# A change to a kernel

A Trainium2 kernel in raw Bass. Each change is traced through the code before it is run; then its result is given, and at the end why.

## The inputs

From the reference program:

~~~python
D_MODEL = 2048
BATCH = 1
SEQ = 256
DEPTH = 2
DEC_BATCH = 8
DEC_SEQ = 1
PAST_LEN = 2048
PAGE_SIZE = 128
N_EVEN = (DEPTH + 1) // 2
N_ODD = DEPTH // 2
EPS = 1e-6
NEG_INF = -1e30
A_HEADS = 16
A_KV_HEADS = 4
A_GROUP = A_HEADS // A_KV_HEADS
HEAD_DIM = 64
A_WIDTH = A_HEADS * HEAD_DIM
A_KV_WIDTH = A_KV_HEADS * HEAD_DIM
WINDOW = 128
SWA_BLOCK = 128
ROPE_THETA = 10000.0
CONV_DIM = D_MODEL // 2
CONV_W = 3
GLA_HEADS = 4
GLA_WIDTH = D_MODEL // 2
GLA_DV = GLA_WIDTH // GLA_HEADS
GLA_DK = GLA_DV // 2
GLA_K_WIDTH = GLA_HEADS * GLA_DK
GLA_RANK = 16
GLA_TAU = 16.0
GLA_CHUNK = 64
POOL_DIM = D_MODEL // 2
POOL_WINDOWS = (2, 4, 8, 16)
POOL_GROUPS = 4
POOL_GDIM = POOL_DIM // POOL_GROUPS
POOL_BUF = 15
D_FF = -(-8 * D_MODEL // (3 * 256)) * 256
EVEN_IN = A_WIDTH + 2 * A_KV_WIDTH + 3 * CONV_DIM
EVEN_OUT = A_WIDTH + CONV_DIM
ODD_IN = 2 * GLA_K_WIDTH + 2 * GLA_WIDTH + GLA_RANK + POOL_DIM
ODD_OUT = GLA_WIDTH + POOL_DIM
~~~

The reference program's inputs, by name, type and shape:

~~~text
x_prompt: float32 [1, 256, 2048]
x_sample: float32 [8, 1, 2048]
cache_swa_k: float32 [1, 8, 128, 4, 64]
cache_swa_v: float32 [1, 8, 128, 4, 64]
state_conv: float32 [1, 8, 2, 1024]
state_gla: float32 [1, 8, 4, 128, 256]
state_pool: float32 [1, 8, 15, 1024]
norm_mix: float32 [2, 2048]
norm_ffn: float32 [2, 2048]
w_in_even: float32 [1, 2048, 4608]
w_out_even: float32 [1, 2048, 2048]
q_norm: float32 [1, 64]
k_norm: float32 [1, 64]
attn_sinks: float32 [1, 16]
conv_w: float32 [1, 3, 1024]
w_in_odd: float32 [1, 2048, 4112]
w_out_odd: float32 [1, 2048, 2048]
w_alpha_up: float32 [1, 16, 512]
b_alpha: float32 [1, 512]
gla_out_norm: float32 [1, 256]
w_pool: float32 [1, 4, 256, 256]
pool_scale: float32 [1, 1024]
w_gate: float32 [2, 2048, 5632]
w_up: float32 [2, 2048, 5632]
w_down: float32 [2, 5632, 2048]
~~~

## The kernel

This version passes the check below. Parts that the changes do not touch are left out, as marked.

~~~python
from contextlib import ExitStack
import numpy as np
import concourse.bass as bass
from concourse import mybir
F32 = mybir.dt.float32
F32R = mybir.dt.float32r
BF16 = mybir.dt.bfloat16
I32 = mybir.dt.int32
ALU = mybir.AluOpType
ACT = mybir.ActivationFunctionType
AX = mybir.AxisListType.X
P = 128
D = 2048
TP, NB = 256, 8
# ... lines 15 to 18 left out
HD, NH, NKV, GRP = 64, 16, 4, 4
PAST = 2048
EPS = 1e-6
GH, GDK, GDV = 4, 128, 256
# ... lines 23 to 26 left out
COLS = 512
# ... lines 28 to 36 left out
GU_ITERS = FF // COLS
# ... lines 38 to 48 left out
G_ODD = G_DN0 + 4
G_OUT_O = G_ODD + 9
G_FFN1 = G_OUT_O + 4
G_DN1 = G_FFN1 + 2 * GU_ITERS
V_MIX, V_FFN, V_CONV, V_PSC, V_BAL, V_GLA, V_Q, V_K = 0, 32, 64, 88, 96, 100, 102, 104
NVEC = 106
C_ID, C_BLK, C_TRI, C_CNT = 0, 128, 256, 384
C_ROW = C_CNT + 4 * 16
C_PART = C_ROW + NB
C_SPLIT = C_PART + 4
C_KEEP = C_SPLIT + 2
C_COS, C_SIN, C_MASK = C_KEEP, C_KEEP + T, C_KEEP + 2 * T
C_HALF = C_MASK + 2 * P
C_ALL = C_HALF + P
QR = 32
OUT_E_ORDER = (4, 5, 6, 0, 1, 2, 3, 7)
ATTN_UNITS = (3, 4, 5, 6)
OUT_O_ORDER = (4, 5, 6, 7, 0, 1, 2, 3)
ZR = 3072
ODD_COLS = (0, None, 512, 1024, 1536, 3088, 3600, 2048, 2560)
ODD_FIRST = (0, None, 10, 18, 26, 34, 42, 50, 58)
ODD_STEPS = tuple(range(8)) + tuple(range(10, 66))
def constants():
    c = np.zeros((P, C_ALL), np.float32)
    r = np.arange(P)
    c[:, C_ID:C_ID + P] = np.eye(P)
    c[:, C_BLK:C_BLK + P] = (r[:, None] // 32) == (r[None, :] // 32)
    half = HD // 2
    inv = np.power(10000.0, -np.arange(half) / half).astype(np.float32)
    pos = np.concatenate([np.arange(TP), np.full(NB, PAST)]).astype(np.float32)
    ang = (pos[None, :] * inv[r % half][:, None]).astype(np.float32)
    c[:, C_COS:C_COS + T] = np.cos(ang)
    c[:, C_SIN:C_SIN + T] = np.sin(ang)
    c[:, C_HALF:C_HALF + P] = (r[:, None] // 32 % 2) == (r[None, :] // HD)
    k = np.arange(P)
    c[:, C_MASK:C_MASK + P] = np.where(k[None, :] >= r[:, None], 0.0, -1e30)
    c[:, C_MASK + P:C_MASK + 2 * P] = np.where(k[None, :] <= r[:, None], 0.0, -1e30)
    c[:, C_TRI:C_TRI + P] = r[:, None] <= r[None, :]
    c[:, C_ROW:C_ROW + NB] = (r[:, None] % NB) == np.arange(NB)[None, :]
    part = r // NB % 4
    c[:, C_PART] = np.choose(part, (1.0, -1.0, 1.0, 0.0))
    c[:, C_PART + 1] = part == 1
    c[:, C_PART + 2] = np.choose(part, (1.0, 1.0, -1.0, 0.0))
    c[:, C_PART + 3] = part == 2
    c[:, C_SPLIT] = np.where(r % 32 < 16, 1.0, -1.0)
    c[:, C_SPLIT + 1] = r % 32 >= 16
    for g, w in enumerate(WIN):
        c[:, C_CNT + 16 * g:C_CNT + 16 * g + 16] = np.float32(1.0) / np.minimum(w, np.arange(16) + 1).astype(np.float32)
    return c
def vectors(a):
    rows = [a[n].reshape(-1, P) for n in ("norm_mix", "norm_ffn", "conv_w", "pool_scale", "b_alpha", "gla_out_norm")]
# ... lines 100 to 106 stand in the diff
DEC_OUT = 54
POOL_AT = (45, 48, 49, 52, 54, 55, 57, 58)
MEAN_AT = (43, 46, 53, 56)
LOAD_AT = {22: (10,), 24: (11,), 26: (14,), 36: (12,), 37: (13,), 38: (4, 5), 39: (6, 7), 40: (8,), 41: (9,), 42: (15,)}
def pairs_before(s):
    return sum(at < s for at in DEC_AT)
def decoder_step(nc, a, o):
    (y_all, o_kv, o_kold, o_vold, o_conv, o_gp, o_gs, o_pp, o_ps) = o
    w_even, w_out_e = a["w_in_even"][0], a["w_out_even"][0]
    w_odd, w_out_o = a["w_in_odd"][0], a["w_out_odd"][0]
    ctx = ExitStack()
    with ctx:
        def sem(name):
            return ctx.enter_context(nc.semaphore(name))
        used = {}
        def put(name, shape, at, dt=F32):
            size = 1
            for s in shape[1:]:
                size *= s
            size *= 2 if dt == BF16 else 4
            used[name] = (at, at + size)
            return nc.alloc_sbuf_tensor_at(name, shape, dt, offset=at)
        def after(name):
            return (used[name][1] + 31) // 32 * 32
        x = put("x", [P, KC, T], 1024)
        xh_t = put("xh", [P, KC // 2, PAIR], after("x"), F32R)
        xl_t = put("xl", [P, KC // 2, PAIR], after("xh"), F32R)
        xh, xl = ([z[:, c // 2, (c % 2) * T:(c % 2 + 1) * T] for c in range(KC)] for z in (xh_t, xl_t))
        raw = put("raw", [P, RING, 2 * COLS], after("xl"))
        whi = put("whi", [P, RING, 2 * COLS], after("raw"), F32R)
        wlo = put("wlo", [P, RING, 2 * COLS], after("whi"), F32R)
        hh_t = put("hh", [P, FC // 2, PAIR], after("wlo"), F32R)
        hl_t = put("hl", [P, FC // 2, PAIR], after("hh"), F32R)
        hh, hl = (z[:, :, 0:2 * T].rearrange("p a (b t) -> p a b t", b=2) for z in (hh_t, hl_t))
        sqs = put("sqs", [P, 2, 4, T], after("hl"))
        acc4, sq4 = sqs[:, 0, :, :], sqs[:, 1, :, :]
        gbuf = put("gbuf", [P, 4, T], after("sqs"))
        ubuf = put("ubuf", [P, 4, T], after("gbuf"))
        rstd = put("rstd", [P, T], after("ubuf"))
        seed = put("seed", [P, T], after("rstd"))
        ones = put("ones", [P, P], after("seed"))
        cst = put("cst", [P, C_KEEP], after("ones"))
        vec = put("vec", [P, NVEC], after("cst"))
        eps = put("eps", [P, 1], after("vec"))
        small = put("small", [P, 64], after("eps"))
        small_a = put("small_a", [P, 1], after("small"))
        soft = put("soft", [P, 2, 6, 8], after("small_a"))
        assert after("soft") <= 229344, after("soft")
        ident = cst[:, C_ID:C_ID + P]
        blk = cst[:, C_BLK:C_BLK + P]
        ya, yb = used["hh"][0], used["hl"][0]
# ... lines 158 to 189 left out
        vtok = put("vtok", [P, 2, 1024], ya, F32R)
        vtokl = put("vtokl", [P, 2, 1024], after("vtok"), F32R)
        assert after("vtokl") <= reg_a
# ... lines 193 to 203 left out
        v3 = put("v3", [P, GDV], after("vf"), F32R)
# ... lines 205 to 216 left out
        oT = [z.rearrange("p c t -> p (c t)")[:, 2 * GDV * (h % 2):2 * GDV * (h % 2 + 1)]
              for h, z in enumerate((ubuf[:, :, :], ubuf[:, :, :], sq4, sq4))]
        dS = put("dS", [P, GDV], reg_b)
        osum, oroot, ovar = small[:, 32:41], small[:, 42:51], small[:, 52:61]
        k2t = put("k2t", [P, 2, 512], reg_b, F32R)
        k2tl = put("k2tl", [P, 2, 512], yb, F32R)
        attl = put("attl", [P, 8, P], after("k2tl"), F32R)
        assert after("attl") <= yb + 4 * PAIR * 4
        atth = put("atth", [P, 8, P], used["gbuf"][0], F32R)
        st = put("st", [P, 2, 2, 256], after("k2t"))
        attS = put("attS", [P, 8, P], after("st"))
        wpool = put("wpool", [P, 8, 256], after("k2t"))
        sgl_a = put("sgl", [P, 4, 2, 256], after("attS"))
        sgl_b = put("sgl_b", [P, 2, 2, 256], used["k2t"][0])
        assert after("sgl_b") <= after("k2t")
# ... lines 232 to 246 left out
        sqj = put("sqj", [P, GDV], after("wuph"))
# ... lines 248 to 251 left out
        ps = ctx.enter_context(nc.psum_tensor("ps", [P, 8, 512], F32))
# ... lines 253 to 337 left out
        vt_ok = sem("vt_ok")
        dl_ps = sem("dl_ps")
        vl_ok = sem("vl_ok")
# ... lines 341 to 398 left out
        def pieces(buf, n):
            slot = buf[:, n % RING, :]
            return [slot] if n else [slot[:, k * COLS:(k + 1) * COLS] for k in range(2)]
# ... lines 402 to 410 left out
        def split_hi(act, n, i=None, step=0, up=None):
# ... lines 412 to 422 left out
            for k, (dst, src) in enumerate(zip(pieces(whi, n), pieces(raw, n))):
                if n == 0 and k == 1:
                    act.wait_ge(raw_head, 16)
                ins = act.activation(dst, src, ACT.Copy)
            ins.then_inc(hi_done, 1)
        def split_lo(dve, n, i=None, step=0):
# ... lines 429 to 431 left out
            for dst, src, hi in zip(pieces(wlo, n), pieces(raw, n), pieces(whi, n)):
                ins = dve.tensor_tensor(dst, src, hi.bitcast(F32), ALU.subtract)
# ... lines 434 to 436 left out
        def _(sp):
            def load(n, w, row, col, i=None, step=0, up=None):
                p = P if up is None else HD
                src = [w[r:r + 2 * p, :].rearrange("(k p) n -> p k n", p=p)[:, :, bass.ds(col, COLS)] for r in (row, up or row)]
# ... lines 441 to 446 left out
            def load_x(p):
                cs = slice(2 * p, 2 * p + 2)
                sp.dma_start(x[:, cs, :], a["x_chunks"][:, cs, :]).then_inc(d_x[p], 16)
            load_x(0)
            sp.dma_start(raw[:, 0, COLS:2 * COLS], w_even[P:2 * P, 0:COLS]).then_inc(raw_head, 16)
            for g in range(3):
                for j in range(IN_UNITS):
# ... lines 454 to 456 left out
                    if g or j:
                        load(U_EVEN + IN_UNITS * g + j, w_even, 2 * P * j, COLS * g)
# ... lines 459 to 463 left out
            with sp.Fori(0, 2, 1) as i:
                for g, base in enumerate((2560, 3584, 1536)):
                    col = sp.snap(i * COLS + base)
                    for j in range(IN_UNITS):
                        load(n0 + IN_UNITS * g + j, w_even, 2 * P * j, col, i=i, step=3 * IN_UNITS)
            with sp.Fori(0, 2, 1) as i:
                for h in range(2):
                    col = i * (2 * COLS) + COLS * h
                    for j in range(IN_UNITS):
# ... lines 473 to 478 left out
                        load(n, w_out_e, lower, col if lower else (i * 2 + h) * COLS, i=i, step=2 * IN_UNITS, up=lower + 4 * HD)
            def ffn(layer, n_gu, n_dn):
                with sp.Fori(0, GU_ITERS, 1) as i:
                    col = sp.snap(i * COLS)
                    for h, w in enumerate((a["w_gate"][layer], a["w_up"][layer])):
                        for j in range(IN_UNITS):
                            load(n_gu + IN_UNITS * h + j, w, 2 * P * j, col, i=i, step=2 * IN_UNITS)
                with sp.Fori(0, 2, 1) as i:
                    for h in range(2):
                        col = i * (2 * COLS) + COLS * h
# ... lines 489 to 499 left out
            with sp.Fori(0, 2, 1) as i:
                for h in range(2):
                    col = i * (2 * COLS) + COLS * h
                    for j in range(IN_UNITS):
                        row = 2 * P * OUT_O_ORDER[j]
                        load(U_OUT_O + IN_UNITS * h + j, w_out_o, row, col if row else (i * 2 + h) * COLS, i=i, step=2 * IN_UNITS)
# ... lines 506 to 511 left out
        def _(pe):
# ... lines 513 to 515 left out
            def unit(n, yhi, ylo, k0, bank, first, last, i=None, step=0, taken=None, single=False, inside=None):
# ... lines 517 to 519 left out
                def hi_part(t):
                    for m, r in enumerate((yhi, ylo)):
                        for kk in range(2):
                            c = kk * COLS + t * P
                            pe.matmul(ps[:, bank + t, 0:T], whi[:, s, c:c + P], r[k0 + kk],
                                      start=first and kk == 0 and m == 0, stop=False)
                def lo_part(t):
                    for kk in range(2):
                        c = kk * COLS + t * P
# ... lines 529 to 574 left out
            def scores(i):
# ... lines 576 to 583 left out
                for at, (p, m) in enumerate((p, m) for p in ps_ for m in range(2)):
                    for a in range(2):
                        for j in range(NKV):
                            rows = slice(32 * j, 32 * (j + 1))
                            mm = pe.matmul(ps[:, 4 + j, at * nk:(at + 1) * nk], qk[rows, 4 * a + 2 * p + m, q * P:(q + 1) * P],
                                           qk[rows, 8 + a, 0:nk], start=a == 0, stop=a == 1)
# ... lines 590 to 602 left out
            def attend(i):
                pe.wait_ge(pT_ok, 2 * i + 2)
                for h in range(2):
                    cs = slice(2 * P * h, 2 * P * (h + 1))
                    for k in range(2):
                        for j in range(2):
                            kv = 2 * h + j
                            mm = pe.matmul(ps[HD * j:HD * (j + 1), 4 + k if i == 0 else 4, cs],
# ... lines 611 to 643 left out
            for u in range(EVEN_GROUPS * IN_UNITS):
# ... lines 645 to 651 left out
                for q, n in enumerate((2, 2, 1)):
# ... lines 653 to 716 left out
                        if q == 0 and j == 0:
                            pe.wait_ge(hid_done, hid - 1)
                        if q == 0 and j == 20:
                            pe.wait_ge(hid_done, hid)
                        unit(U2 + DN_UNITS * q + j, hh_c, hl_c, 2 * j, 4 * (q % 2), j == 0, j == DN_UNITS - 1,
                             single=layer == 1 and q == 3)
            out_proj(U_OUT_E, G_OUT_E, OUT_E_ORDER, 3 * EVEN_GROUPS, True)
            ffn(0, U_FFN0, G_FFN0, 1)
            def gate_rank():
                pe.wait_ge(evac_g, G_ODD + 2)
                pe.wait_ge(wu_ok, 2)
                pe.wait_ge(z_ok, 1)
                for h in range(GH):
                    pe.matmul(ps[:, 4 + h, 0:T], wuph[:, h * P:(h + 1) * P], z2[:, :], start=True, stop=False)
                    mm = pe.matmul(ps[:, 4 + h, 0:T], wupl[:, h * P:(h + 1) * P], z2[:, :], start=False, stop=True)
                mm.then_inc(gk_ps, 1)
            def rank():
                pe.wait_ge(wu_ok, 1)
                pe.wait_ge(evac_g, G_ODD)
                for c in range(KC):
                    rows = slice(32 * (c % 4), 32 * (c % 4 + 1))
                    mm = pe.matmul(ps[rows, 7, 0:T], wr[:, c, :, :].rearrange("p a r -> p (a r)"), x[:, c, :], start=c < 4, stop=c >= KC - 4)
                mm.then_inc(gk_ps, 1)
            def att():
                pe.wait_ge(kd_ok, 1)
                pe.wait_ge(zb_ok, 1)
                for h in range(GH):
                    for q in range(2):
                        at, cs = 2 * (h % 2) + q, slice(q * P, (q + 1) * P)
                        mm = pe.matmul(ps[:, 4 + h // 2, at * P:(at + 1) * P], sq4[:, h, cs], qg[:, h, cs], start=True, stop=True)
                mm.then_inc(att_ps, 1)
            def k2_T():
                pe.wait_ge(k2_ok, 1)
                pe.wait_ge(att_ok, 1)
                for q in range(2):
                    for h in range(GH):
                        pe.transpose(ps[:, 5 + q, h * P:(h + 1) * P], ubuf[:, h, q * P:(q + 1) * P], ident)
                pe.wait_ge(kpad_ok, 1)
                pe.transpose(ps[:, 7, 0:P], kpad[:, :, :, :].rearrange("p h r b -> p (h r b)"), ident).then_inc(k2t_ps, 1)
            def v_T(half):
                pe.wait_ge(evac_g, G_ODD + 4 + half)
                pe.wait_ge(k2t_ok, 1)
                pe.wait_ge(k2l_ok, 1)
                if half:
                    pe.wait_ge(st_ok, 2)
                    pe.wait_ge(go_ok, 2)
                    pe.wait_ge(lo3_ok, 1)
                    pe.wait_ge(vpad_ok, 2)
                    for e in range(2):
                        pe.transpose(ps[:, 7, e * P:(e + 1) * P], vpad[:, e, :, :, :].rearrange("p h r b -> p (h r b)"), ident)
                for q in range(2):
                    for t in range(4):
# ... lines 769 to 782 stand in the diff
                pe.wait_ge(st_ok, h + 1)
                pe.wait_ge(att_ok, 1)
                if h >= 2:
                    pe.wait_ge(go_ok, h - 1)
                if h == 1:
                    pe.wait_ge(lo3_ok, 1)
                if h == 3:
                    pe.wait_ge(v3_ok, 1)
                out = ps[:, 7 if h % 2 else 4, :]
# ... lines 792 to 798 stand in the diff
            def dec_outer(i):
                pe.wait_ge(kdg, 2 * i + 2)
                if i == 0:
                    pe.wait_ge(v3_ok, 1)
                    pe.wait_ge(st_ok, 4)
                    pe.wait_ge(go_ok, 4)
                else:
                    pe.wait_ge(sg_ok, 4 * i)
                mixed = sum(at < DEC_AT[i] for at in POOL_AT)
                if mixed:
                    pe.wait_ge(pml, mixed)
                for k in range(2):
                    for h in range(GH):
                        rows = slice(QR * h, QR * (h + 1))
                        mm = pe.matmul(ps[:, 4 + h, k * GDV:(k + 1) * GDV], kdiag[rows, 2 * i + k, :], v3[rows, :], start=True, stop=True)
                mm.then_inc(kv_o, 1)
            def dec_out(b):
                if b == 0:
                    pe.wait_ge(sg_ok, 2 * NB)
                for h in range(GH):
                    mm = pe.matmul(ps[32 * h:32 * h + NB, 7, 0:GDV], qz[:, h, NB * b:NB * (b + 1)], sgl(2 * b + h // 2)[:, h % 2, :],
                                   start=b == 0, stop=b == NB - 1)
                mm.then_inc(so_ps, 1)
            def pool_mix(c):
                g, m = divmod(c, 2)
                pe.wait_ge(dmix_ok, g + 1)
                pe.wait_ge(d_wp, 16)
                pe.wait_ge(sg_ok, 4 * pairs_before(POOL_AT[c]) - 2)
                if c:
                    pe.wait_ge(pml, c)
                for k in range(2):
                    mm = pe.matmul(ps[:, 4, 0:T], wpool[:, 2 * g + k, m * P:(m + 1) * P], dmix[g % 2][:, k, :],
                                   start=k == 0, stop=k == 1)
                mm.then_inc(pm_ps, 1)
            def out_T(half):
                pe.wait_ge(dg_ok, half + 1)
                if half:
                    pe.wait_ge(oc_ok, 1)
                else:
                    pe.wait_ge(pml, 8)
                    pe.wait_ge(sg_ok, 16)
                for t in range(4):
                    h, e = 2 * half + t // 2, t % 2
                    rows = slice(32 * h, 32 * h + NB)
                    pe.transpose(ps[:, 4 + t, TP:T], dS[rows, e * P:(e + 1) * P], ident[rows, rows])
                for t in range(4):
                    h, e = 2 * half + t // 2, t % 2
                    for q in range(2):
                        mm = pe.transpose(ps[:, 4 + t, q * P:(q + 1) * P], oT[h][:, q * GDV + e * P:q * GDV + (e + 1) * P], ident)
                mm.then_inc(oss, 1)
            tiles_before = 3 * EVEN_GROUPS
            for q, (col, s0) in enumerate(zip(ODD_COLS, ODD_FIRST)):
# ... lines 851 to 854 left out
                for j in range(IN_UNITS):
# ... lines 856 to 877 left out
                    for k, h in GLA_AT:
                        if s == k:
                            gla_delta(h)
                    for k, h in GLA_AT:
# ... lines 882 to 896 left out
        def _(act):
# ... lines 898 to 903 left out
            act.dma_start(raw[:, 0, 0:COLS], w_even[0:P, 0:COLS]).then_inc(raw_full[0], 16)
            def head_hi(p):
                act.wait_ge(d_x[p], 16)
                for c in (2 * p, 2 * p + 1):
                    ins = act.activation(xh[c], x[:, c, :], ACT.Copy, scale=vec[:, V_MIX + c:V_MIX + c + 1])
# ... lines 909 to 912 left out
            def norm_prep(m, g, taken, base):
                c0 = 4 * g
                act.wait_ge(evac_g, taken)
                for t in range(4):
                    ins = act.activation(xh[c0 + t], x[:, c0 + t, :], ACT.Copy, scale=vec[:, base + c0 + t:base + c0 + t + 1])
# ... lines 918 to 945 left out
            def take_pT(i, h):
# ... lines 947 to 949 left out
                act.activation(pT[:, h, :, :], ps[:, 4 + 2 * h:6 + 2 * h, :], ACT.Copy).then_inc(pT_ok, 1)
            def out_hi(i):
                q, ps_ = rnd(i)
                act.wait_ge(pv_done, i + 1)
                for k, p in enumerate(ps_):
                    act.activation(yh[:, p:NKV:2, :, q * P:(q + 1) * P],
                                   ps[:, 4 + k, :].rearrange("p (a b t) -> p a b t", a=2, b=2), ACT.Copy).then_inc(oh_done, 1)
# ... lines 957 to 959 left out
            for u in range(EVEN_GROUPS * IN_UNITS):
# ... lines 961 to 989 left out
                for q, n in enumerate((2, 2, 1)):
# ... lines 991 to 998 left out
                if u == 30:
                    act.wait_ge(kv_ps, 1)
                    act.activation(vT[:, :, :].rearrange("p q c -> p (q c)"), ps[:, 4, :], ACT.Copy).then_inc(kv_tok, 1)
# ... lines 1002 to 1014 left out
                for h in range(2):
                    if u == (53, 71)[h]:
                        act.wait_ge(conv_y, h + 1)
                        act.activation(yh[:, 4 + 2 * h:6 + 2 * h, :, :], by_two(gbuf[:, :, :]), ACT.Copy).then_inc(conv_h, 1)
# ... lines 1019 to 1025 left out
                if u == ATT + 19:
                    act.wait_ge(pTS_ps, 1)
                    act.activation(pTS[:, :], ps[:, 5, P:P + HD], ACT.Copy).then_inc(pTS_ok, 1)
                if u == ATT + 22:
                    act.wait_ge(pvS, 1)
                    act.activation(sT[:, :], ps[:, 7, 0:P], ACT.Copy).then_inc(oR_ok, 1)
                if u == ATT + 25:
                    act.wait_ge(oS_ok, 1)
                    act.activation(yh[:, 0:4, :, TP:T], prod[:, :].rearrange("p (a c b) -> p a c b", a=4, c=2), ACT.Copy).then_inc(oh_done, 1)
# ... lines 1035 to 1042 left out
            def ffn(layer, U, G, m):
                def gate_up(i, peeled):
# ... lines 1045 to 1053 left out
                    act.activation(dst, by_two(ubuf[:, :, :]), ACT.Copy).then_inc(hh_done, 1)
# ... lines 1055 to 1086 left out
                if 6 <= q < 10 or q == 15:
                    act.wait_ge(go_ps, 4)
                if 10 <= q < 12:
                    act.wait_ge(att_ps, 1)
                if 12 <= q < 14:
                    act.wait_ge(vt_ps, 2)
                    act.wait_ge(vpad_ok, 2)
                act.dma_start(sgl(q), gla_in[:, b, 2 * hp:2 * hp + 2, :]).then_inc(d_gs[q // 4], 16)
            for q in range(4):
                dec_load(q)
            def key_rows(b):
                if b == 0:
                    act.wait_ge(lo3_ok, 1)
                act.activation(kdiag[:, b, :], k3[:, :].bitcast(F32), ACT.Copy, scale=cst[:, C_ROW + b:C_ROW + b + 1]).then_inc(kdg, 1)
            def pool_rows(half):
                hs = slice(4 * half, 4 * half + 4)
                act.wait_ge(evac_g, G_ODD + 6 + half)
                act.dma_start(o_pp[:, hs, :], ext[:, :, TP:TP + PB]).then_inc(d_pt[0], 16)
                act.dma_start(o_ps[:, hs, :], pst[:, hs, :]).then_inc(d_pt[1], 16)
            for turn, s in enumerate(ODD_STEPS):
                split_hi(act, U_ODD + turn + AHEAD)
                if s == 5:
                    root(2)
                if s == 5:
                    act.wait_ge(d_odd, 16 * 2)
                    act.activation(wuph[:, :], wup[:, :], ACT.Copy).then_inc(wu_hi, 1)
                if s == 10:
                    act.wait_ge(evac_g, G_ODD + 2)
                    act.activation(z2[:, :], zr[:, :], ACT.Copy, scale=cst[:, C_SPLIT:C_SPLIT + 1]).then_inc(z_hi, 1)
                if s == 12:
                    act.wait_ge(zb_ok, 1)
                    own(act.activation(sq4[:, :, :], acc4[:, :, :], ACT.Abs))
                if s == 13:
                    own(act.activation(sq4[:, :, :], sq4[:, :, :], ACT.Exp, scale=-1.0))
                    act.activation(sq4[:, :, :], sq4[:, :, :], ACT.Ln, bias=ones[:, 0:1]).then_inc(ln_ok, 1)
                if s == 16:
                    act.wait_ge(b_ok, 1)
                    act.activation(acc4[:, :, :], gbuf[:, :, :], ACT.Exp, scale=1.0 / 16)
                    act.wait_ge(b_ok, 2)
                    act.activation(sq4[:, :, 0:TP], ubuf[:, :, 0:TP], ACT.Exp, scale=-1.0 / 16)
                    act.activation(ubuf[:, :, 0:TP], ubuf[:, :, 0:TP], ACT.Exp, scale=1.0 / 16).then_inc(eb_ok, 1)
                if s == 18:
                    act.wait_ge(df_ok, 1)
                    act.activation(ubuf[:, :, 0:TP], ubuf[:, :, 0:TP], ACT.Exp, scale=1.0 / 16).then_inc(edf_ok, 1)
                if s == 22:
                    act.wait_ge(att_ok, 1)
                    act.activation(atth[:, :, :], attS[:, :, :], ACT.Copy).then_inc(atth_ok, 1)
                if s == 24:
                    act.wait_ge(k2t_ps, 1)
                    act.activation(k3[:, :], ps[:, 7, 0:P], ACT.Copy, scale=cst[:, C_PART:C_PART + 1])
                    act.activation(k2t[:, :, :], ps[:, 5:7, :], ACT.Copy).then_inc(k2t_ok, 1)
                for half in range(2):
                    if s == 27 + 8 * half:
                        act.wait_ge(vt_ps, half + 1)
# ... lines 1141 to 1147 stand in the diff
                        out = ps[:, 7 if h % 2 else 4, :]
                        act.activation(oT[h], out, ACT.Copy)
                        if h:
                            act.wait_ge(go_ok, h)
                        for q in range(2):
                            ins = act.activation(sqj[:, :], out[:, q * GDV:(q + 1) * GDV], ACT.Square,
                                                 accum_out=osum[:, 2 * h + q:2 * h + q + 1])
                            if q == 0:
                                own(ins)
                        ins.then_inc(go_ok, 1)
                        act.wait_ge(st_ok, h + 1)
                        act.dma_start(o_gp[0, 0, h], st[:, h % 2, 1, :]).then_inc(d_go[h % 2], 16)
                if s == 40:
                    act.wait_ge(d_go[0], 32)
                    act.wait_ge(d_go[1], 32)
                    act.wait_ge(go_ps, 4)
                    act.dma_start(wpool[:, :, :], a["w_pool"][0].rearrange("g (k p) n -> p (g k) n", p=P)).then_inc(d_wp, 16)
                if 26 <= s < 26 + NB:
                    key_rows(s - 26)
                for i in range(4):
                    if s in DEC_STORED[i]:
                        hp = DEC_STORED[i].index(s)
                        for k in range(2):
                            q = 4 * i + 2 * k + hp
                            act.wait_ge(sg_ok, 4 * i + 2 * hp + k + 1)
                            act.dma_start(gla_o[:, q // 2, 2 * (q % 2):2 * (q % 2) + 2, :], sgl(q)).then_inc(d_gso[i], 16)
                for q in LOAD_AT.get(s, ()):
                    dec_load(q)
                for half in range(2):
                    if s == 42 + 8 * half:
                        pool_rows(half)
                if s in POOL_AT:
                    c = POOL_AT.index(s)
                    act.wait_ge(pm_ps, c + 1)
                    act.activation(hh_c[8 + c], ps[:, 4, 0:T], ACT.Copy,
                                   scale=vec[:, V_PSC + c:V_PSC + c + 1]).then_inc(pmh, 1)
                if s == 56:
                    act.wait_ge(so_ps, NB)
                    act.wait_ge(d_gso[1], 16 * 4)
                    rows = slice(0, 32 * 3 + NB)
                    act.activation(dS[rows, :], ps[rows, 7, 0:GDV], ACT.Copy)
                    own(act.activation(sqj[rows, :], ps[rows, 7, 0:GDV], ACT.Square, accum_out=osum[rows, 8:9]))
                    inverse_root(oroot, ovar, osum, GDV).then_inc(ostd, 1)
                if s in (57, 65):
                    act.wait_ge(evac_g, G_ODD + 8 + (s - 57) // 8)
                    act.activation(gbuf[:, :, :], gbuf[:, :, :], ACT.Silu).then_inc(sg_silu, 1)
                if s == 63:
                    act.wait_ge(d_gso[1], 16 * 4)
                    act.wait_ge(d_gso[2], 16 * 4)
                for half in range(2):
                    if s == (63, 65)[half]:
                        act.wait_ge(oc_ok, half + 1)
                        act.activation(yh[:, 2 * half:2 * half + 2, :, :], oF[:, 2 * half:2 * half + 2, :, :], ACT.Copy).then_inc(och, 1)
# ... lines 1201 to 1219 left out
        def _(dve):
# ... lines 1221 to 1225 left out
            def head_lo(p):
                dve.wait_ge(xh_done, p + 1)
                for c in (2 * p, 2 * p + 1):
                    ins = dve.scalar_tensor_tensor(xl[c], x[:, c, :], vec[:, V_MIX + c:V_MIX + c + 1], xh[c].bitcast(F32),
                                                   ALU.mult, ALU.subtract)
                ins.then_inc(xl_done, 1)
            def norm_rest(r, c0, base):
                dve.wait_ge(xh_done, r + 5)
                for c in range(c0, c0 + 4):
                    ins = dve.scalar_tensor_tensor(xl[c], x[:, c, :], vec[:, base + c:base + c + 1], xh[c].bitcast(F32),
                                                   ALU.mult, ALU.subtract)
# ... lines 1237 to 1298 left out
            def out_lo(i):
                q, ps_ = rnd(i)
                for k, p in enumerate(ps_):
                    dve.wait_ge(oh_done, i + (1 if i else 0) + k + 1)
                    at = (slice(0, P), slice(p, NKV, 2), slice(0, 2), slice(q * P, (q + 1) * P))
                    dve.tensor_tensor(yl[at], ps[:, 4 + k, :].rearrange("p (a b t) -> p a b t", a=2, b=2), yh[at].bitcast(F32),
                                      ALU.subtract).then_inc(o_done, 1)
# ... lines 1306 to 1318 left out
            for u in range(EVEN_GROUPS * IN_UNITS):
# ... lines 1320 to 1367 left out
                for h in range(2):
                    if u == 71 and h:
                        conv_times(1)
                    if u == (54, 71)[h]:
                        dve.wait_ge(conv_h, h + 1)
                        dve.tensor_tensor(yl[:, 4 + 2 * h:6 + 2 * h, :, :], by_two(gbuf[:, :, :]),
                                          yh[:, 4 + 2 * h:6 + 2 * h, :, :].bitcast(F32), ALU.subtract).then_inc(conv_l, 1)
                for q, n in enumerate((2, 2, 1)):
# ... lines 1376 to 1378 left out
                for q, n in enumerate((2, 2, 1)):
# ... lines 1380 to 1393 left out
                    if u == (17, 20, 28)[q]:
                        dve.wait_ge(q_sin, q + 1)
                        dve.tensor_tensor(z[:, 0, :, :], z[:, 0, :, :], turned[:, 1, :, :], ALU.subtract)
# ... lines 1397 to 1416 left out
                for h, steps_at in enumerate(((44, 45, 52), (67, 69, 70))):
# ... lines 1418 to 1426 left out
                if u == ATT + 24:
# ... lines 1428 to 1434 left out
                    for r in range(2):
                        rows = slice(HD * r, HD * (r + 1))
                        mine = ps[rows, 5, 0:P].rearrange("p (q r c b) -> p q r c b", q=2, r=2, c=4)[:, :, r, :, :]
                        sums = prod[rows, :].rearrange("p (q c b) -> p q c b", q=2, c=4)
                        ins = dve.tensor_tensor(sums, mine, sums, ALU.add)
                    ins.then_inc(oS_ok, 1)
                if u == ATT + 25:
                    dve.wait_ge(oh_done, 5)
                    dve.wait_ge(oS_ok, 1)
                    dve.tensor_tensor(yl[:, 0:4, :, TP:T], prod[:, :].rearrange("p (a c b) -> p a c b", a=4, c=2),
                                      yh[:, 0:4, :, TP:T].bitcast(F32), ALU.subtract).then_inc(o_done, 1)
# ... lines 1446 to 1460 left out
            def ffn(layer, U, G, m):
                scale = rstd[:, :].unsqueeze(1).broadcast_to([P, 4, T])
                it = 11 * layer
                def gate_up(i, peeled):
# ... lines 1465 to 1480 left out
                    at = slice(0, 2) if i is None else bass.ds(dve.snap(i * 2), 2)
                    dve.wait_ge(hh_done, at_turn(dve, i, 1, it + 1))
                    dve.tensor_tensor(hl[:, at, :, :], by_two(ubuf[:, :, :]), hh[:, at, :, :].bitcast(F32), ALU.subtract).then_inc(hid_done, 1)
# ... lines 1484 to 1511 left out
            group_end = {s0 + IN_UNITS - 1: q for q, s0 in enumerate(ODD_FIRST) if s0 is not None}
            def gla_states(h):
# ... lines 1514 to 1517 left out
                own(dve.tensor_copy(st[:, h % 2, 0, :], ps[:, 5 + h % 2, 0:GDV]))
                ins = dve.scalar_tensor_tensor(st[:, h % 2, 1, :], st[:, h % 2, 0, :], acc4[:, h, TP - 1:TP],
                                               ps[:, 5 + h % 2, GDV:2 * GDV], ALU.mult, ALU.add)
                ins.then_inc(st_ok, 1)
            def dec_state(i, hp):
                dve.wait_ge(kv_o, i + 1)
                dve.wait_ge(d_gs[i], 16 * 4)
                for k in range(2):
                    b = 2 * i + k
                    for h in (2 * hp, 2 * hp + 1):
                        state = sgl(2 * b + hp)[:, h % 2, :]
                        ins = dve.scalar_tensor_tensor(state, state, acc4[:, h, TP + b:TP + b + 1],
                                                       ps[:, 4 + h, k * GDV:(k + 1) * GDV], ALU.mult, ALU.add)
                    ins.then_inc(sg_ok, 1)
            def window_means(g):
# ... lines 1533 to 1542 left out
                dve.scalar_tensor_tensor(dmix_g[:, :, 16:TP], sm[:, :, 16:TP], 1.0 / w, u[:, :, 16:TP], ALU.mult, ALU.subtract)
# ... lines 1544 to 1546 left out
                dve.tensor_tensor(dmix_g[:, :, 0:16], dmix_g[:, :, 0:16], u[:, :, 0:16], ALU.subtract)
                dve.scalar_tensor_tensor(dmix_g[:, :, TP:T], small[:, 0:16].rearrange("p (c b) -> p c b", c=2), 1.0 / w, new,
                                         ALU.mult, ALU.subtract).then_inc(dmix_ok, 1)
            for turn, s in enumerate(ODD_STEPS):
# ... lines 1551 to 1595 left out
                if s == 6:
                    dve.wait_ge(wu_hi, 1)
                    dve.tensor_tensor(wupl[:, :], wup[:, :], wuph[:, :].bitcast(F32), ALU.subtract).then_inc(wu_ok, 1)
# ... lines 1599 to 1601 left out
                                             ALU.mult, ALU.add).then_inc(z_ok, 1)
                if s == 11:
                    dve.wait_ge(gk_ps, 2)
                    for h in range(GH):
                        ins = dve.tensor_scalar(acc4[:, h, :], ps[:, 4 + h, 0:T], vec[:, V_BAL + h:V_BAL + h + 1], None, ALU.add)
                    ins.then_inc(zb_ok, 1)
                    dve.memset(attS[:, :, :], 0.0)
                    dve.memset(qz[:, :, :], 0.0)
                    dve.memset(osum[:, 8:9], 1.0)
                if s == 14:
                    dve.wait_ge(ln_ok, 1)
                    dve.wait_ge(zb_ok, 1)
                    own(dve.scalar_tensor_tensor(acc4[:, :, :], acc4[:, :, :], 0.0, sq4[:, :, :], ALU.min, ALU.subtract))
                if s == 15:
                    dve.wait_ge(d0_ok, 3)
                    flat = [z[:, :, :].rearrange("p h t -> p (h t)") for z in (gbuf, d0, acc4)]
                    dve.tensor_tensor_scan(flat[0], flat[1], flat[2], 0.0, ALU.mult, ALU.add).then_inc(b_ok, 1)
                    bb = gbuf[:, :, 0:TP].rearrange("p h (n t) -> p h n t", n=2)
                    dve.wait_ge(b_ok, 1)
                    dve.tensor_tensor(ubuf[:, :, 0:TP].rearrange("p h (n t) -> p h n t", n=2), bb,
                                      bb[:, :, :, CH - 1:CH].broadcast_to([P, GH, 2, P]), ALU.subtract).then_inc(b_ok, 1)
                if s == 17:
                    scale = GDK ** -0.5
                    dve.wait_ge(eb_ok, 1)
                    dve.wait_ge(evac_g, G_ODD + 3)
                    dve.wait_ge(b_ok, 1)
                    for hp in range(2):
                        ins = dve.tensor_scalar(qz[:, 2 * hp:2 * hp + 2, 0:64:NB + 1], qg[:, 2 * hp:2 * hp + 2, TP:T],
                                                scale, None, ALU.mult)
                    own(dve.scalar_tensor_tensor(q2[:, :, :], qg[:, :, P:TP], scale, acc4[:, :, P:TP], ALU.mult, ALU.mult))
                    dve.scalar_tensor_tensor(qg[:, :, 0:TP], qg[:, :, 0:TP], scale, ubuf[:, :, 0:TP], ALU.mult, ALU.mult)
                    dve.tensor_tensor(sq4[:, :, 0:TP], kg[:, :, 0:TP], sq4[:, :, 0:TP], ALU.mult).then_inc(kd_ok, 1)
                if s == 18:
                    bb = gbuf[:, :, 0:TP].rearrange("p h (n t) -> p h n t", n=2)
                    dve.wait_ge(kd_ok, 1)
                    dve.tensor_tensor(ubuf[:, :, 0:TP].rearrange("p h (n t) -> p h n t", n=2),
                                      bb[:, :, :, P - 1:P].broadcast_to([P, GH, 2, P]), bb, ALU.subtract).then_inc(df_ok, 1)
                if s == 19:
                    dve.wait_ge(edf_ok, 1)
                    dve.tensor_tensor(ubuf[:, :, 0:TP], kg[:, :, 0:TP], ubuf[:, :, 0:TP], ALU.mult).then_inc(k2_ok, 1)
                if s == 21:
                    dve.wait_ge(att_ps, 1)
                    dve.wait_ge(k2_ok, 1)
                    mask = cst[:, C_TRI:C_TRI + P].bitcast(I32).unsqueeze(1).broadcast_to([P, 8, P])
                    dve.copy_predicated(attS[:, :, :], mask, ps[:, 4:6, :].rearrange("p b (q c) -> p (b q) c", q=4)).then_inc(att_ok, 1)
                if s == 23:
                    dve.wait_ge(atth_ok, 1)
                    dve.tensor_tensor(attl[:, :, :], attS[:, :, :], atth[:, :, :].bitcast(F32), ALU.subtract).then_inc(attl_ok, 1)
                if s == 24:
                    dve.wait_ge(k2t_ok, 1)
                    dve.tensor_tensor(k2tl[:, :, :], ps[:, 5:7, :], k2t[:, :, :].bitcast(F32), ALU.subtract).then_inc(k2l_ok, 1)
# ... lines 1653 to 1663 stand in the diff
                    if s == k:
                        gla_states(h)
                if s == 39:
                    dve.wait_ge(k2t_ps, 1)
                    dve.wait_ge(vt_ps, 2)
                    dve.wait_ge(k2_ok, 1)
                    dve.memset(ext[:, :, 0:PB], 0.0).then_inc(pad_ok, 1)
                if s == 57:
                    dve.wait_ge(ostd, 1)
                    own(refine(oroot, ovar, osum, oroot))
                    rows = slice(0, 32 * 3 + NB)
                    dve.tensor_scalar(dS[rows, :], dS[rows, :], oroot[rows, 8:9], None, ALU.mult)
                if s in (57, 58):
                    for h in (2 * s - 114, 2 * s - 113):
                        for q in range(2):
                            part = oT[h][:, q * GDV:(q + 1) * GDV]
                            ins = dve.tensor_scalar(part, part, oroot[:, 2 * h + q:2 * h + q + 1], None, ALU.mult)
                    ins.then_inc(dg_ok, 1)
                for i in range(4):
                    if s in DEC_TAKEN[i]:
                        dec_state(i, DEC_TAKEN[i].index(s))
                if s in MEAN_AT:
                    window_means(MEAN_AT.index(s))
                if s in POOL_AT:
                    c = POOL_AT.index(s)
                    dve.wait_ge(pmh, c + 1)
                    dve.scalar_tensor_tensor(hl_c[8 + c], ps[:, 4, 0:T], vec[:, V_PSC + c:V_PSC + c + 1],
                                             hh_c[8 + c].bitcast(F32), ALU.mult, ALU.subtract).then_inc(pml, 1)
                for half in range(2):
                    hs = slice(2 * half, 2 * half + 2)
                    if s == (62, 65)[half]:
                        dve.wait_ge(sg_silu, half + 1)
                        dve.wait_ge(oss, half + 1)
                        for t in range(4):
                            ins = dve.scalar_tensor_tensor(oF[:, 2 * half + t // 2, t % 2, :], ps[:, 4 + t, 0:T],
                                                           vec[:, V_GLA + t % 2:V_GLA + t % 2 + 1], gbuf[:, t, :], ALU.mult, ALU.mult)
                        ins.then_inc(oc_ok, 1)
                    if s == 65:
                        dve.wait_ge(och, half + 1)
                        dve.wait_ge(oc_ok, half + 1)
                        dve.tensor_tensor(yl[:, hs, :, :], oF[:, hs, :, :], yh[:, hs, :, :].bitcast(F32), ALU.subtract).then_inc(ocl, 1)
            out_proj(U_OUT_O, 3, V_FFN + KC)
            ffn(1, U_FFN1, G_FFN1, 3)
        @block.gpsimd
        def _(pool):
            steps = [0]
            def own(ins):
                steps[0] += 1
                ins.then_inc(pl, 1)
                pool.wait_ge(pl, steps[0])
            pool.memset(eps[:, :], EPS).then_inc(ms_done, 1)
# ... lines 1715 to 1722 left out
            for j in range(NKV):
                p, r = divmod(j, 2)
                rows = slice(32 * j, 32 * (j + 1))
                for a in range(2):
                    ins = pool.tensor_copy(to[HD * r + 32 * a:HD * r + 32 * (a + 1), p, :, 32 * r:32 * (r + 1):NB],
                                           qk[rows, 4 * a:4 * a + 4, TP:T].rearrange("p c b -> p b c"))
            ins.then_inc(qd_ok, 1)
            for j in range(NKV):
                p, r = divmod(j, 2)
                rows = slice(32 * j, 32 * (j + 1))
                k = qk[rows, 8:10, TP:T].unsqueeze(2).broadcast_to([32, 2, 4, NB])
                ins = pool.tensor_tensor(prod2[rows, :, p, 32 * r:32 * (r + 1)].rearrange("p a (c b) -> p a c b", c=4),
                                         qk[rows, 0:8, TP:T].rearrange("p (a c) b -> p a c b", a=2), k, ALU.mult)
# ... lines 1736 to 1747 left out
            for half in range(2):
                pool.wait_ge(evac_g, G_ODD + 4 + half)
                for e in range(2):
                    ins = pool.tensor_copy(vpad[:, e, 2 * half:2 * half + 2, :, :],
# ... lines 1752 to 1779 left out
_OUTS = [(P, KC, T), (P, 2, 2, T - P), (NB, P - 1, NKV, HD), (NB, P - 1, NKV, HD), (P, 8, 26), (1, 1, GH, GDK, GDV),
         (1, NB, GH, GDK, GDV), (P, 8, PB), (P, 8, P)]
def chunked(rows):
    n = rows.shape[-1] // P
    return np.ascontiguousarray(np.moveaxis(rows.reshape(rows.shape[:-1] + (n, P)), (-1, -2), (0, 1)))
def unchunked(t):
    return np.ascontiguousarray(np.moveaxis(t, (0, 1), (-1, -2)).reshape(t.shape[2:] + (t.shape[0] * t.shape[1],)))
def kernel(**inputs):
# ... lines 1788 to 1805 left out
    o = [nc.dram_tensor(f"out_{i}", s, F32, kind="ExternalOutput").ap() for i, s in enumerate(_OUTS)]
# ... lines 1807 to 1819 left out
~~~

## The check

Each version is built for the chip and then run in the instruction-level simulator with its race detector on. The run must end, and the outputs must be finite and agree with the reference within bounds. A version can fail by a data race, a semaphore race, a deadlock, NaN or inf, wrong values, a read of memory that it has not written, or a refusal by the build. The simulator fills memory that was never written with NaN and refuses most reads of bytes that still belong to an earlier tile.

## Change 1, to the kernel above

~~~diff
--- before.py
+++ after.py
@@ -100,7 +100,7 @@
     rows += [np.tile(a[n][:, 32 * h:32 * (h + 1)], (1, 4)) for n in ("q_norm", "k_norm") for h in range(2)]
     return np.ascontiguousarray(np.concatenate(rows, axis=0).T)
 SGL = 2 * NB
-GLA_AT = ((29, 0), (30, 1), (37, 2), (38, 3))
+GLA_AT = ((28, 0), (29, 1), (36, 2), (37, 3))
 DEC_AT = (39, 43, 46, 50)
 DEC_TAKEN = ((40, 42), (44, 45), (47, 48), (51, 52))
 DEC_STORED = ((42, 44), (46, 47), (49, 50), (53, 54))
@@ -769,14 +769,14 @@
                         mm = pe.transpose(ps[:, 5 + q, t * P:(t + 1) * P], vf[:, t, q * P:(q + 1) * P], ident)
                 mm.then_inc(vt_ps, 1)
             def gla_delta(h):
-                pe.wait_ge(vt_ok, h // 2 + 1)
+                pe.wait_ge(vt_ok, 2 * (h // 2) + 2)
                 if h:
                     pe.wait_ge(st_ok, h)
-                pe.wait_ge(vl_ok, h // 2 + 1)
                 pe.wait_ge(k2l_ok, 1)
+                rows, cols = slice(h * P, (h + 1) * P), slice(h * GDV, (h + 1) * GDV)
                 for q in range(2):
-                    rows, cols = slice(h * P, (h + 1) * P), slice(h * GDV, (h + 1) * GDV)
-                    for n, (k2, v) in enumerate(((k2t, vtok), (k2t, vtokl), (k2tl, vtok))):
+                    pe.wait_ge(vl_ok, 2 * (h // 2) + q + 1)
+                    for n, (k2, v) in enumerate(((k2t, vtok), (k2tl, vtok), (k2t, vtokl))):
                         mm = pe.matmul(ps[:, 5 + h % 2, q * GDV:(q + 1) * GDV], k2[:, q, rows], v[:, q, cols], start=n == 0, stop=n == 2)
                 mm.then_inc(dl_ps, 1)
             def gla_out(h):
@@ -792,7 +792,7 @@
                 pe.wait_ge(attl_ok, 1)
                 for q in range(2):
                     cols = slice(h * GDV, (h + 1) * GDV)
-                    for n, (s_, v) in enumerate(((atth, vtok), (atth, vtokl), (attl, vtok))):
+                    for n, (s_, v) in enumerate(((atth, vtok), (attl, vtok), (atth, vtokl))):
                         pe.matmul(out[:, q * GDV:(q + 1) * GDV], s_[:, 2 * h + q, :], v[:, q, cols], start=n == 0, stop=q == 0 and n == 2)
                 mm = pe.matmul(out[:, GDV:2 * GDV], q2[:, h, :], st[:, h % 2, 0, :], start=False, stop=True)
                 mm.then_inc(go_ps, 1)
@@ -1141,7 +1141,8 @@
                         cs = slice(half * COLS, (half + 1) * COLS)
                         if half:
                             act.activation(v3[:, :], ps[:, 7, 0:GDV], ACT.Copy, scale=cst[:, C_PART + 2:C_PART + 3])
-                        act.activation(vtok[:, :, cs], ps[:, 5:7, :], ACT.Copy).then_inc(vt_ok, 1)
+                        for q in range(2):
+                            act.activation(vtok[:, q, cs], ps[:, 5 + q, :], ACT.Copy).then_inc(vt_ok, 1)
                 for k, h in GLA_AT:
                     if s == k + 1:
                         act.wait_ge(go_ps, h + 1)
@@ -1653,11 +1654,13 @@
                     dve.scalar_tensor_tensor(k3[:, :], ps[:, 7, 0:P], cst[:, C_PART + 1:C_PART + 2], k3[:, :].bitcast(F32),
                                              ALU.mult, ALU.add).then_inc(lo3_ok, 1)
                 if s in (27, 35):
-                    cs = slice((s - 27) // 8 * COLS, ((s - 27) // 8 + 1) * COLS)
-                    dve.wait_ge(vt_ok, (s - 27) // 8 + 1)
-                    dve.tensor_tensor(vtokl[:, :, cs], ps[:, 5:7, :], vtok[:, :, cs].bitcast(F32), ALU.subtract).then_inc(vl_ok, 1)
+                    half = (s - 27) // 8
+                    cs = slice(half * COLS, (half + 1) * COLS)
+                    for q in range(2):
+                        dve.wait_ge(vt_ok, 2 * half + q + 1)
+                        dve.tensor_tensor(vtokl[:, q, cs], ps[:, 5 + q, :], vtok[:, q, cs].bitcast(F32), ALU.subtract).then_inc(vl_ok, 1)
                 if s == 35:
-                    dve.wait_ge(vt_ok, 2)
+                    dve.wait_ge(vt_ok, 3)
                     dve.scalar_tensor_tensor(v3[:, :], ps[:, 7, 0:GDV], cst[:, C_PART + 3:C_PART + 4], v3[:, :].bitcast(F32),
                                              ALU.mult, ALU.add).then_inc(v3_ok, 1)
                 for k, h in GLA_AT:
~~~

### Trace

1. The diff in order.
 - `GLA_AT` becomes (28,0),(29,1),(36,2),(37,3), so delta, states and output work run one odd step earlier.
 - `gla_delta` waits `vt_ok` for 2 or 4 and waits `vl_ok` per q. Its products are reordered into banks 5 and 6.
 - `gla_out` swaps its second and third products, in banks 4 and 7.
 - ACT splits the `vtok` copy per q, so `vt_ok` counts to 4.
 - DVE splits `vtokl` the same way, so `vl_ok` counts to 4. The `v3` wait becomes `vt_ok` 3.

2. Semaphore numbering. ACT increments `vt_ok` to 1 (half 0, q 0), 2 (half 0, q 1), 3 and 4. DVE waits `2 * half + q + 1`, which is 1, 2, 3, 4. PE waits `2 * (h // 2) + 2`, which is 2, 2, 4, 4. PE waits `vl_ok` for 1 and 2 when h is 0 or 1, and for 3 and 4 when h is 2 or 3. Each semaphore has one incrementing engine in the printed lines, and the Trainium skill's page on PSUM gives ScalarE and VectorE as strict FIFO. Every value therefore names one instruction. Any further waiter on these two would sit in omitted lines; the printed ones are all renumbered.

3. Does DVE collide with ACT in a PSUM bank? With `vt_ok` at 1, DVE reads `ps[:, 5, :]` while ACT reads `ps[:, 6, :]`. The Trainium skill's PSUM page makes a collision a matter of same bank and quadrant, and these banks differ. DVE reaches bank 6 only after `vt_ok` 2, when ACT has finished it. Half 1 repeats this with 3 and 4.

4. Does PE write a bank that is still read? For h=0, q=0 it writes bank 5, columns 0:256. ACT has left both banks (`vt_ok` 2), and DVE has left bank 5 (`vl_ok` 1). DVE may still be reading bank 6, which h=0 never writes, since `5 + h % 2` is 5 for both q. Before q=1 comes `vl_ok` 2, so the read `vtokl[:, 1, cols]` is ordered too. For h=1, bank 6 is written after `vl_ok` 2 was already seen. For h=2, bank 5 is written after `vt_ok` 4 and `vl_ok` 3, and `st_ok` 2 shows DVE finished the states of h=0 and h=1. For h=3, bank 6 follows `vl_ok` 4 and `st_ok` 3.

5. Reads of halves. For h=0 and h=1 `cols` are 0:256 and 256:512, inside the half 0 slice 0:512. For h=2 and h=3 they are 512:1024, inside half 1. All four (q, half) quarters of `vtok` and `vtokl` are written under those names, and the per-q shapes are [128, 512] on both sides. ScalarE and VectorE may read PSUM and write SBUF, so the operands are legal.

6. Product order. In `gla_delta`, n=0 starts and n=2 stops for each q. The start for q=1 clears the bank's written bits, but the q=0 sum is complete and its data stays. In `gla_out`, q=1 starts, accumulates three products, and then `q2` with `st` adds with start False on columns 256:512, whose bits q=1 set. The set of products is unchanged: hi·hi, lo·hi, hi·lo. `attl` is covered by the `attl_ok` wait before the loop, and `k2tl` by `k2l_ok`. Only rounding can move.

7. `gla_out` has no `vl_ok` wait of its own in the printed lines. Is `vtokl` ordered? `gla_delta` of the same h comes earlier on the PE queue and waits for both quarters of that half, which settles it.

8. `v3`. In half 1 ACT writes `v3` from bank 7, then copies q=0 with `vt_ok` 3. That increment follows `v3` in ACT's FIFO. DVE's wait of 3 thus keeps the relation that the old 2 had, and the preceding loop has already waited for 4. The bank 7 read by DVE follows ACT's read of it. `gla_out(3)` writes bank 7 only after `v3_ok` 1.

9. Does the earlier `GLA_AT` close a waiting cycle? ACT and DVE handle half 0 at 27, with DVE waiting on ACT and ACT on `vt_ps` 1. PE reaches delta(0) at 28, DVE states(0) at 28, PE out(0) and ACT's take at 29. At 29 PE's delta(1) waits `st_ok` 1, from DVE at 28. At 30 out(1) waits `st_ok` 2 and `lo3_ok` from DVE at 24. ACT's take at 30 raises `go_ok` to 2, which `v_T(1)` needs before ACT's turn 35. Half 1 lands at 35, delta(2) at 36, delta(3) at 37, out(3) at 38 with `go_ok` 2 from ACT's turn 37. `dec_outer(0)` waits `st_ok` 4 and `go_ok` 4 at 39, both raised by turn 38. No printed wait points to a later turn. The PE step that calls `v_T` is in omitted lines. ACT's turns 27 and 35 need its result, and if it is issued no later than those steps it precedes deltas at 28 and 36.

10. Buffers whose use moved. `oT[0]` and `oT[1]` overwrite `ubuf` at 29 and 30; `k2_T` read `ubuf` earlier on the PE queue than the matmuls behind `go_ps`. `oT[2]` and `oT[3]` overwrite `sq4`, last read by `att`, likewise earlier. `st[:, 0]` is rewritten by states(2) after `dl_ps` 3, behind out(0) on PE; the wait on the `o_gp` store would sit in the omitted head of `gla_states`. `st` is the same tile as before, and `dec_load` guards with `go_ps`, `att_ps` or `vt_ps` counts rather than steps where printed. Loads 4 and 5 at turn 38 now follow ACT's wait for `go_ps` 4 instead of 3, which is stronger.

11. Python names. The DVE block now binds `half` and `q` inside a turn. Later loops rebind `half`, and the printed later code assigns its own `q` before using it. On ACT the new loop over q precedes loops that bind q again.

12. Weighing. The riskiest new access is PE's write of bank 5 for delta(0), q=0, while DVE may still be reading bank 6. `pe.wait_ge(vl_ok, 2 * (h // 2) + q + 1)`, together with `vt_ok` 2, closes it. The remaining doubt is the unprinted position of `v_T` and the head of `gla_states`. The forecast is that the version passes.

Verdict before the run: it passes the check (chance of passing: 88 in 100).

### Result

The version passed the check. It also gave the right result on a Trainium2 chip.

## Why change 1 passed

A near version failed with a data race:

~~~text
PsumBankConflict: PSUM bank conflict (core 0): DVE READ(ps) and the earlier Activation READ(ps) both use PSUM bank 5, partitions 0-31, and nothing orders them: the earlier instruction is Activation instruction #601 and engine DVE is only synchronized with Activation instructions through #600.
Prior Instruction I-14383 : ACT Activation out=[dt.float32r@vtok_91_set+256:[[2048, 128], [1024, 2], [1, 256]]] in=[dt.float32@ps_set+2816:[[4096, 128], [512, 2], [1, 256]], 0, 1, 0] func=ActivationFunctionType.Copy  update:S[vt_ok]++1
[cut]
~~~

From that version to this one (the hunks that bear on the fault; one other is left out):

~~~diff
--- before.py
+++ after.py
@@ -1140,9 +1139,9 @@
                     if s == 27 + 8 * half:
                         act.wait_ge(vt_ps, half + 1)
+                        cs = slice(half * COLS, (half + 1) * COLS)
                         if half:
                             act.activation(v3[:, :], ps[:, 7, 0:GDV], ACT.Copy, scale=cst[:, C_PART + 2:C_PART + 3])
-                        for e in range(2):
-                            act.activation(vtok[:, :, half * COLS + e * GDV:half * COLS + (e + 1) * GDV],
-                                           ps[:, 5:7, e * GDV:(e + 1) * GDV], ACT.Copy).then_inc(vt_ok, 1)
+                        for q in range(2):
+                            act.activation(vtok[:, q, cs], ps[:, 5 + q, :], ACT.Copy).then_inc(vt_ok, 1)
                 for k, h in GLA_AT:
                     if s == k + 1:
@@ -1656,9 +1655,9 @@
                                              ALU.mult, ALU.add).then_inc(lo3_ok, 1)
                 if s in (27, 35):
-                    for e in range(2):
-                        h = (s - 27) // 4 + e
-                        dve.wait_ge(vt_ok, h + 1)
-                        dve.tensor_tensor(vtokl[:, :, h * GDV:(h + 1) * GDV], ps[:, 5:7, e * GDV:(e + 1) * GDV],
-                                          vtok[:, :, h * GDV:(h + 1) * GDV].bitcast(F32), ALU.subtract).then_inc(vl_ok, 1)
+                    half = (s - 27) // 8
+                    cs = slice(half * COLS, (half + 1) * COLS)
+                    for q in range(2):
+                        dve.wait_ge(vt_ok, 2 * half + q + 1)
+                        dve.tensor_tensor(vtokl[:, q, cs], ps[:, 5 + q, :], vtok[:, q, cs].bitcast(F32), ALU.subtract).then_inc(vl_ok, 1)
                 if s == 35:
                     dve.wait_ge(vt_ok, 3)
~~~

The easiest place to break is the hand-over of banks 5 and 6 from ACT to DVE. DVE now starts on the first piece while ACT still copies the second. That holds because the pieces are cut by bank: ACT reads `ps[:, 5 + q, :]` and increments `vt_ok` once per q, and DVE waits `2 * half + q + 1` before reading the same bank. At `vt_ok` 1, ACT can be only in bank 6 while DVE is in bank 5.

The near version cut by columns. ACT read `ps[:, 5:7, e * GDV:(e + 1) * GDV]`, so each piece touched both banks. In the message, ACT #601 writes `vtok` at +256 and reads PSUM at element 2816 = 5 * 512 + 256, which is half 0, e = 1. DVE was ordered only through #600, likely the e = 0 copy, so its e = 0 read met #601 in bank 5. Disjoint columns do not help. The message reports two reads, and the PSUM page says reads against reads in one bank and quadrant collide too.

PE is held off by `pe.wait_ge(vt_ok, 2 * (h // 2) + 2)`, when ACT has left both banks, and by `vl_ok` for q = 0, when DVE has left bank 5. For h = 1, delta(0) has already waited for `vl_ok` 2 before bank 6 is written.

The trace in hindsight. Step 3 decided it: ACT and DVE are in different banks at `vt_ok` 1, the exact overlap that the near version got wrong. Step 4 closes the PE side. Step 12 ranks PE's bank 5 write as riskiest, while the near run points at step 3's pair.

Step 9 is false in "out(3) at 38 with `go_ok` 2 from ACT's turn 37". `go_ok` 2 comes from ACT's take of h = 1 at turn 30, as that step said earlier; turn 37 takes h = 2 and raises it to 3. The wait is still met.

The turns of `gla_out` and `v_T` in step 9, and the store wait in `gla_states` in step 10, rested on left-out lines. The pass shows no fault there in the build or the simulator; the chip run gave the right result.

To carry over. When a PSUM evacuation shared by two engines is split so that they overlap, check that each semaphore step releases whole banks (or separate quadrants), not columns of banks the first engine still reads; two reads conflict too.
